# A change to a kernel

A Trainium2 kernel in Tile. Each change is traced through the code before it is run; then its result is given, and at the end why.

## The inputs

From the reference program:

~~~python
D_MODEL = 1024
BATCH = 1
SEQ = 256
DEPTH = 2
GRID_W = 64
CTX_LEN = 256
HEAD_DIM = 64
Q_BLOCK = 128
ROPE_THETA = 10000.0
EPS = 1e-6
N_EVEN = (DEPTH + 1) // 2
N_ODD = DEPTH // 2
A_WIDTH = D_MODEL // 2
A_GROUPS = A_WIDTH // HEAD_DIM
CHUNK = 128
B_HEADS = D_MODEL // (4 * HEAD_DIM)
B_WIDTH = B_HEADS * 2 * HEAD_DIM
E_SPLITS = (A_WIDTH, 2 * A_WIDTH, 2 * A_WIDTH + B_WIDTH, 2 * A_WIDTH + 2 * B_WIDTH)
E_IN = 2 * A_WIDTH + 3 * B_WIDTH
C_HEADS = (D_MODEL // 2) // HEAD_DIM
C_KV_HEADS = 2
C_GROUP = C_HEADS // C_KV_HEADS
C_WIDTH = C_HEADS * HEAD_DIM
C_KV_WIDTH = C_KV_HEADS * HEAD_DIM
D_WIDTH = D_MODEL // 2
D_BLOCKS = D_WIDTH // HEAD_DIM
CONV_W = 4
LRU_C = 8.0
O_SPLITS = (C_WIDTH, C_WIDTH + C_KV_WIDTH, C_WIDTH + 2 * C_KV_WIDTH, C_WIDTH + 2 * C_KV_WIDTH + D_WIDTH)
O_IN = C_WIDTH + 2 * C_KV_WIDTH + 2 * D_WIDTH
FFN_DIM = 2816
N_EXPERTS = 8
TOP_K = 2
kernel_name = 'hybrid_diffusion_gmlp_diffattn_gqa_rglru_moe'
~~~

The reference program's inputs, by name, type and shape:

~~~text
x: float32 [1, 256, 1024]
c: float32 [1, 1024]
ctx: float32 [1, 256, 1024]
c_ctx: float32 [1024]
w_mod: float32 [2, 1024, 6144]
b_mod: float32 [2, 6144]
norm_mix_g: float32 [2, 1024]
norm_ffn_g: float32 [2, 1024]
w_out: float32 [2, 1024, 1024]
e_w_in: float32 [1, 1024, 2560]
a_norm_g: float32 [1, 512]
a_ws: float32 [1, 8, 128, 128]
a_bs: float32 [1, 8, 128]
b_qnorm_g: float32 [1, 64]
b_knorm_g: float32 [1, 64]
b_lq1: float32 [1, 64]
b_lk1: float32 [1, 64]
b_lq2: float32 [1, 64]
b_lk2: float32 [1, 64]
b_subln_g: float32 [1, 128]
ffn_w1: float32 [1, 1024, 2816]
ffn_w3: float32 [1, 1024, 2816]
ffn_w2: float32 [1, 2816, 1024]
o_w_in: float32 [1, 1024, 1792]
c_qnorm_g: float32 [1, 64]
c_knorm_g: float32 [1, 64]
d_conv_w: float32 [1, 4, 512]
d_conv_b: float32 [1, 512]
d_wa: float32 [1, 2, 8, 64, 64]
d_ba: float32 [1, 2, 512]
d_wx: float32 [1, 2, 8, 64, 64]
d_bx: float32 [1, 2, 512]
d_lambda: float32 [1, 2, 512]
router_w: float32 [1, 1024, 8]
router_b: float32 [1, 8]
moe_w1: float32 [1, 8, 1024, 2816]
moe_w3: float32 [1, 8, 1024, 2816]
moe_w2: float32 [1, 8, 2816, 1024]
~~~

## The kernel

This version passes the check below. Parts that the changes do not touch are left out, as marked.

~~~python
import math
from collections import deque
from contextlib import ExitStack, nullcontext
import numpy as np
import concourse.bacc as bacc
import concourse.bass as bass
import concourse.tile as tile
from concourse import mybir
from concourse.bass_utils import run_bass_kernel_spmd
F32 = mybir.dt.float32
F32R = mybir.dt.float32r
I32 = mybir.dt.int32
# ... lines 13 to 17 left out
D = 1024
T = 256
FF = 2816
# ... lines 21 to 27 left out
CAPS = tuple(32 * g for g in GROUPS)
BUNDLES = (
    (((0, 0),) * 4,),
    (tuple((1, g) for g in range(4)), ((1, 4), (2, 0), (2, 1), (2, 2))),
    (((5, 0), (5, 1), (6, 0), (6, 1)),),
    (((3, 0), (3, 1), (3, 2), (4, 0)), ((4, 1), (4, 2), (7, 0), (7, 1))),
)
# ... lines 35 to 40 stand in the diff
    c[:, C_ID:C_ID + 128] = np.eye(128)
    c[:, C_TRI:C_TRI + 128] = np.triu(np.ones((128, 128)), 1)
    c[:, C_IOTA:C_IOTA + 128] = np.arange(128)
    c[:, C_IOTA2:C_IOTA2 + 128] = np.arange(128) % 32
    half = 16
    freqs = np.float32(10000.0) ** (-np.arange(half, dtype=np.float32) / np.float32(half))
    t = np.arange(T)
    cos = np.zeros((T, 64), np.float32)
    sin = np.zeros((T, 64), np.float32)
    for a, pos in enumerate((t // GRID_W, t % GRID_W)):
        ang = pos.astype(np.float32)[:, None] * freqs[None, :]
        for b, sgn in enumerate((1.0, -1.0)):
# ... lines 53 to 68 left out
def layout(inputs):
    a = {n: np.ascontiguousarray(np.asarray(v)) for n, v in inputs.items()}
    wr = a["router_w"][0].reshape(8, 128, NE).transpose(1, 0, 2).reshape(128, 64)
    vec = np.concatenate([a[n].reshape(-1, 128).T for n, _ in SMALL] + [wr], axis=1)
    brow = np.zeros((32, 512), np.float32)
    for q, (l, s) in enumerate(DEFERRED):
        for half in range(2):
            brow[q * 4 + half * 2:q * 4 + half * 2 + 2] = a["b_mod"][l, s * 1024 + half * 512:s * 1024 + half * 512 + 512]
    gone = [n for n, _ in SMALL if n != "norm_ffn_g"] + ["router_w"]
    return {**{n: v for n, v in a.items() if n not in gone}, "vec": np.ascontiguousarray(vec), "brow": brow, "cst": shape_constants()}
FILL = dict(
    k0=((0, 6),), v0=((0, 8),), va0=((0, 7),), ua0=((0, 9), (0, 4), (0, 5)), out0=(),
    ffn=((), ((0, 10),), ((0, 11),), ((1, 0), (1, 4)), ((1, 2), (1, 5)), ((1, 1), (1, 6)), ((1, 3), (1, 7)), ((1, 8), (1, 9)), ((1, 10), (1, 11))),
)
VEC = ((0, 9),)
DEFERRED = ((0, 2), (0, 5), (1, 2), (1, 3), (1, 4), (1, 5))
class Net:
    def __init__(self, tc, I, out):
        self.tc, self.nc, self.I, self.out = tc, tc.nc, I, out
        self.es = ExitStack()
# ... lines 89 to 94 stand in the diff
    def spawn(self, gen, delay=0):
        task = [delay, gen]
        self.tasks.append(task)
        if delay <= 0:
            self.advance(task)
    def advance(self, task):
        try:
# ... lines 102 to 104 left out
    def pump(self, n=1):
        for _ in range(n):
            for task in list(self.tasks):
                task[0] -= 1
                if task[0] <= 0:
                    self.advance(task)
    def drain(self):
        while self.tasks:
            self.pump()
    def pool(self, name, bufs=1, **k):
        return self.tc.tile_pool(name=name, bufs=bufs, reuse_waits="tile", **k)
    def ps(self, name="ps"):
        return self.pp.tile([128, 512], F32, tag="ps", name=name)
    def row(self, name="row", dt=F32):
        return self.rp.tile([128, 512], dt, tag="row", name=name)
    def split(self, hi, lo, src):
        a = self.nc.scalar.activation(hi, src, AF.Copy)
        return a.ins, self.nc.vector.tensor_tensor(lo, src, hi, op=ALU.subtract).ins
    def extra_weights(self, pool, raw, split, last=None):
        if pool is None:
            self.ring = deque(x for x in self.ring if x[0] is self.wp)
            self.xw = None
        else:
            self.ring.extendleft([(pool, "raw", raw)] * raw)
            self.xw = (pool, raw, split)
        self.xend = 1 << 30 if last is None else 1 + max(i for i, w in enumerate(self.plan) if w["key"] == last)
    def wtile(self, kind, dt):
        if kind == "raw":
            pool, tag, bufs = self.ring[0]
            self.ring.rotate(-1)
            return pool.tile([128, 2048], dt, tag=tag, name="raw", bufs=bufs)
        more = 0 if self.xw is None else self.xw[2]
# ... lines 137 to 151 stand in the diff
                for p0, p1, src in w["parts"]:
                    self.load = self.nc.sync.dma_start(w["raw"][p0:p1], src() if callable(src) else src)
            if w["split"] and splits > 0:
                splits -= 1
                if w["hl"] is None:
                    a, b = w["shape"]
                    hi, lo = (self.wtile(k, F32R)[:, 0:a * b].rearrange("p (a b) -> p a b", a=a) for k in ("whi", "wlo"))
                    nc, raw = self.nc, w["raw"]
                    nc.scalar.activation(hi, raw, AF.Copy)
                    n = 0 if self.share is None else int(self.share * b) // 32 * 32
                    nc.vector.tensor_tensor(lo[:, :, n:], raw[:, :, n:], hi[:, :, n:], op=ALU.subtract)
                    if n:
                        nc.gpsimd.tensor_tensor(lo[:, :, :n], raw[:, :, :n], hi[:, :, :n], op=ALU.subtract)
                    w["hl"] = (hi, lo)
    def W(self, key):
        w = self.plan[self.pos]
        assert w["key"] == key, (w["key"], key)
        self.ahead(None, 1 if w["split"] else 0)
        self.pos += 1
        self.last = w["raw"]
        return w["hl"] if w["split"] else w["raw"]
    def mm3(self, o, lh, ll, rh, rl, start, stop):
        mm = self.nc.tensor.matmul
        mm(o, lh, rh, start=start, stop=False)
        mm(o, lh, rl, start=False, stop=False)
        mm(o, ll, rh, start=False, stop=stop)
    def powm(self, out, ss, n):
        g = self.nc.gpsimd
        g.tensor_scalar(out, ss, 1.0 / n, EPS, op0=ALU.mult, op1=ALU.add)
        g.tensor_tensor(out, out, self.mhalf[:, 0:out.shape[-1]] if len(out.shape) == 2 else self.mhalf, op=ALU.pow)
    def setup(self):
        nc, I, es = self.nc, self.I, self.es
        self.cp = es.enter_context(self.pool("const"))
        self.xp = es.enter_context(self.pool("xres"))
        self.wp = es.enter_context(self.pool("weights"))
        self.ring.extend([(self.wp, "raw", 3)] * 3)
        self.mp = es.enter_context(self.pool("small", bufs=2))
        self.dp = es.enter_context(self.pool("dram", space=bass.MemoryType.DRAM))
        self.pp = es.enter_context(self.pool("psum", bufs=8, space=PSUM))
        cp = self.cp
        vec = cp.tile([128, I["vec"].shape[1]], F32, name="vec")
        nc.sync.dma_start(vec, I["vec"])
        self.ahead(2, 0)
# ... lines 195 to 198 left out
        X = self.xp.tile([128, 4, D], F32, name="X")
        self.X = X
        for b in range(4):
            nc.sync.dma_start(X[:, b], I["ctx" if b > 1 else "x"][0, (b % 2) * 128:(b % 2 + 1) * 128])
# ... lines 203 to 210 left out
        self.hs = ExitStack()
# ... lines 212 to 267 left out
        nc, I, cp, cst = self.nc, self.I, self.cp, self.cst
# ... lines 269 to 295 left out
    def plan_mod(self, *chunks):
        for l, ci in chunks:
            for h in range(2):
                src = self.I["w_mod"][l, h * 512:(h + 1) * 512, ci * 512:(ci + 1) * 512]
                self.plan_w(("mod", l, ci, h), src.rearrange("(k p) f -> p k f", p=128), (4, 512), False)
    def mod_chunk(self, l, ci, delay=1):
        nc, I = self.nc, self.I
        s, half = ci // 2, ci % 2
        ps = self.ps("pmod")
        for h in range(2):
            raw = self.W(("mod", l, ci, h))
            for k in range(4):
                nc.tensor.matmul(ps[k * 32:k * 32 + 32], self.cv[:, h * 4 + k], raw[:, k], start=h == 0, stop=h == 1,
                                 tile_position=(0, 32 * k))
        if (l, s) in DEFERRED:
            hi, lo = self.row("mrh", F32R), self.row("mrl", F32R)
# ... lines 312 to 339 left out
    def mod_vec(self, p, l, ci, delay):
        v = self.nc.vector
        s, half = ci // 2, ci % 2
        acc = [p.tile([128, 512], F32, tag="macc", name="macc", bufs=4) for _ in range(1 if l == 1 and s > 1 else 2)]
        for h in range(2):
            raw = self.W(("mod", l, ci, h))
# ... lines 346 to 353 left out
    def mod_sum(self, l, s, half, acc):
        nc = self.nc
        if (l, s) in DEFERRED:
            pr = self.ps("pmr")
            i = 32 - 2 * (DEFERRED.index((l, s)) * 2 + half)
            for j, a in enumerate(acc):
                hi, lo = self.row("mrh", F32R), self.row("mrl", F32R)
# ... lines 361 to 383 left out
    def mod_wide(self, pool, l, s, js=(0,), out=None, col=None):
# ... lines 385 to 389 left out
        for j in js:
            G = pool.tile([128, D], F32, tag="ga", name="ga", bufs=len(js)) if out is None else out
            src = d.rearrange("(a j) f -> j a f", j=2)[j]
            nc.sync.dma_start(G.rearrange("p (a f) -> p a f", a=2), src.partition_broadcast(128))
            Gs.append(G)
        if col is not None:
            src = d.rearrange("(a j) (k p) -> j p a k", j=2, p=128)[0]
# ... lines 397 to 399 left out
    def rms(self, b, scratch):
        nc = self.nc
        ss = self.mp.tile([128, 2], F32, tag="ss", name="ss", bufs=8)
        rs = self.mp.tile([128, 1], F32, tag="rs", name="rs", bufs=8)
# ... lines 404 to 408 left out
    def rstd(self, b, out):
        rs = self.rms(b, out)
        for i, o in enumerate(out):
            self.nc.vector.tensor_scalar(o, self.X[:, b, i * 512:(i + 1) * 512], rs, None, op0=ALU.mult)
    def norm_T(self, l, which, b, xn, k4):
# ... lines 414 to 422 left out
        for i in range(4):
            cs = slice(i * 128, (i + 1) * 128)
# ... lines 425 to 431 left out
        hi, lo = (h[:, ks, b * 128:(b + 1) * 128] for h in self.hT)
        nc.vector.tensor_copy(hi, t3)
        nc.vector.tensor_tensor(lo, t3, hi, op=ALU.subtract)
    def norm_block(self, l, which, b, ready=None):
# ... lines 436 to 442 left out
    def until(self, cond):
        while not cond():
            self.pump()
# ... lines 446 to 449 left out
    def rows_half(self, key, h, ps, blocks, n, w=None):
        nk = 2048 // n
        hi, lo = self.W((key, h)) if w is None else w
# ... lines 453 to 462 left out
        ps = [self.ps() for _ in blocks]
# ... lines 464 to 480 left out
    def head_norm_rope(self, ps, nh, tabs, b, perm=False):
        nc = self.nc
        W = nh * 64
        t1, qn = self.row("t1")[:, 0:W], self.row("qn")[:, 0:W]
        ss = self.mp.tile([128, 8], F32, tag="hss", name="hss", bufs=4)[:, 0:nh]
        rs = self.mp.tile([128, 8], F32, tag="hrs", name="hrs", bufs=4)[:, 0:nh]
        v3 = lambda a: a.rearrange("p (h d) -> p h d", d=64)
        nc.scalar.activation(t1, ps, AF.Square)
        nc.vector.tensor_reduce(ss, v3(t1), axis=AX.X, op=ALU.add)
# ... lines 490 to 513 left out
        nc.scalar.activation(out, ps, AF.Copy, scale=0.5)
# ... lines 515 to 520 left out
        self.nc.vector.tensor_tensor(lo, ps, hi, op=ALU.subtract)
# ... lines 522 to 528 left out
        order = [h * 4 + k for h in halves for k in range(4)]
# ... lines 530 to 535 left out
        def mm(kk, b, ps, w):
            bs = slice(b * 128, (b + 1) * 128)
            self.mm3(ps, yT[0][:, kk, bs], yT[1][:, kk, bs], w[0][:, kk % 4], w[1][:, kk % 4], kk == order[0], kk == order[-1])
        y_tile(order[0])
        y_tile(order[1])
        ps = [self.ps() for _ in blocks]
        for i, kk in enumerate(order):
# ... lines 543 to 575 left out
        Ps, ss = [], []
# ... lines 577 to 593 left out
        PT = self.row("PT")
# ... lines 595 to 608 left out
        nc.vector.tensor_tensor(v3(yb), v3(po), r4.unsqueeze(2).broadcast_to([128, 4, 128]), op=ALU.mult)
        nc.gpsimd.tensor_tensor(v3(yb), v3(yb), self.sub.unsqueeze(1).broadcast_to([128, 4, 128]), op=ALU.mult)
    def startup(self, mp):
        nc = self.nc
        X4 = range(4)
        with self.pool("start") as p:
# ... lines 615 to 653 left out
            self.drain()
# ... lines 655 to 658 left out
            self.drain()
# ... lines 660 to 665 left out
    def layer0_mixer(self):
        nc, I = self.nc, self.I
# ... lines 668 to 671 left out
        ps = self.startup(p)
        with self.pool("mix0b") as p:
# ... lines 674 to 705 left out
                    po = self.ps("po")
# ... lines 707 to 715 left out
                ss = self.mp.tile([128, 1], F32, tag="ss", name="ss", bufs=8)
                rs = self.mp.tile([128, 1], F32, tag="rs", name="rs", bufs=8)
# ... lines 718 to 749 left out
            self.drain()
# ... lines 751 to 765 left out
    def plan_ffn(self):
        I = self.I
        last = FF // 256 - 1
# ... lines 769 to 790 left out
                po = {(f, m): self.ps("ph") for f in range(2) for m in range(2)} if c == 0 else {}
# ... lines 792 to 800 left out
                                po[f, m] = self.ps("ph")
# ... lines 802 to 814 left out
            def down(cs, gs):
                ws = [self.W(("ffn_w2", c)) for c in cs]
                steps = [(g, w, f) for g, w in zip(gs, ws) for f in range(2)]
                for b2 in range(2):
                    py = {(b, n): self.ps("py") for b in (0, 1) for n in (0, 1)}
                    for i, ((gh, gl), w, f) in enumerate(steps):
                        for b in range(2):
                            bs = slice((b2 * 2 + b) * 128, (b2 * 2 + b + 1) * 128)
                            for n in range(2):
                                ns = slice(n * 512, (n + 1) * 512)
                                self.mm3(py[b, n], gh[:, f, bs], gl[:, f, bs], w[0][:, f, ns], w[1][:, f, ns], i == 0, i == len(steps) - 1)
                            self.pump()
                        if b2 == 0 and i == 0:
                            self.ahead()
                    for (b, n), o in py.items():
                        ns = slice(n * 512, (n + 1) * 512)
                        y, x = Y[:, b2 * 2 + b, ns], self.X[:, b2 * 2 + b, ns]
                        if cs[0] == 0:
                            nc.vector.tensor_copy(y, o)
                        elif cs[-1] < last:
                            nc.vector.tensor_tensor(y, y, o, op=ALU.add)
                        else:
                            t = self.row("res")
                            nc.vector.tensor_tensor(t, o, G[b2][:, ns], op=ALU.mult)
                            nc.vector.tensor_tensor(x, x, t, op=ALU.add)
                            if n == 1:
                                self.spawn(self.norm_block(1, 0, b2 * 2 + b, self.ready))
# ... lines 842 to 857 left out
        for m, dst in enumerate((rs, ivs)):
# ... lines 859 to 876 left out
    def lru(self, R, rs, ivs, As, gate, yr):
        nc = self.nc
        for group in LRU_GROUPS:
# ... lines 880 to 883 left out
            for t in group:
                for d, (r, iv, a) in enumerate(zip(rs, ivs, As)):
# ... lines 886 to 888 left out
                    xa, xb, init = a[:, t, 0:256], iv[:, t, 0:256], hc[:, 255:256]
                    if d:
                        va, vb = va[:, ::-1], vb[:, ::-1]
                        xa, xb = xa[:, ::-1], xb[:, ::-1]
# ... lines 893 to 901 left out
    def attend1(self, b, g, po, S, qT, kT, v, yr):
# ... lines 903 to 913 left out
        for n in range(2):
# ... lines 915 to 917 left out
            PT = self.row("PT")
# ... lines 919 to 934 left out
        for nm, c0 in (("q", 0), ("kv", 512), ("xr", 1280), ("g", 768)):
# ... lines 936 to 941 left out
    def layer1_mixer(self, p, yr):
        nc, I = self.nc, self.I
# ... lines 944 to 948 left out
        ready = self.ready
        with ExitStack() as es:
# ... lines 951 to 960 left out
            R = lp.tile([128, 4, 2, 512], F32, name="R")
            rs = [R[:, :, d] for d in range(2)]
# ... lines 963 to 985 left out
            def kv_proj():
                hi, lo = self.W(("kv", 0))
# ... lines 988 to 1000 left out
            def attention():
                while not all((n, b) in ready for n in "qk" for b in range(2 if n == "q" else 4)):
                    yield 1
                for b in range(2):
                    po = self.ps("po")
# ... lines 1006 to 1016 left out
            def xr_proj():
                for c in range(2):
                    hi, lo = self.W(("xr", c))
                    for f in range(2):
                        t = c * 2 + f
                        cs = slice(f * 128, (f + 1) * 128)
# ... lines 1023 to 1036 left out
            def gate_proj():
                for c in range(2):
                    hi, lo = self.W(("g", c))
                    for f in range(2):
                        cs = slice(f * 128, (f + 1) * 128)
# ... lines 1042 to 1056 left out
            self.drain()
    def moe_consts(self, p):
        nc, v = self.nc, self.nc.vector
        AB = p.tile([128, 2, 8], F32, name="AB")
        self.BA = p.tile([128, 2, D], F32, tag="xt", name="BA", bufs=1)
        for i in range(2):
            self.mod_wide(None, 1, 3 + i, out=self.BA[:, i], col=AB[:, i])
        for half in range(2):
            gr = self.row("gr")
            cs = slice(half * 512, (half + 1) * 512)
# ... lines 1067 to 1079 left out
        self.ss = p.tile([128, 2, 2], F32, name="ssr")
# ... lines 1081 to 1096 left out
    def moe_norm(self, b, c):
        nc, v = self.nc, self.nc.vector
        cs = slice(c * 512, (c + 1) * 512)
# ... lines 1100 to 1102 left out
        if c:
            rs = self.mp.tile([128, 1], F32, tag="rs", name="rs", bufs=8)
            nc.gpsimd.tensor_tensor(rs, self.ss[:, b, 0:1], self.ss[:, b, 1:2], op=ALU.add)
            self.powm(rs, rs, D)
# ... lines 1107 to 1110 left out
        xT = self.row("xT")
        nc.scalar.activation(xT, pt, AF.Copy)
        (v if c else nc.gpsimd).tensor_tensor(hr[:, cs], x[:, cs], A2[:, cs], op=ALU.mult)
# ... lines 1114 to 1116 left out
        elif b == 0:
# ... lines 1118 to 1123 left out
        if c:
            v.scalar_tensor_tensor(self.lg[:, b], pl, rs, self.lb, op0=ALU.mult, op1=ALU.add)
            rank = self.rt.tile([128, 1, 8], F32, name=f"rank{b}")
            self.ranks(self.rt, rank, self.lg[:, b:b + 1], 8)
            last = v.tensor_scalar(self.V[:, 4 + b], rank[:, 0], 1.5, None, op0=ALU.is_lt)
            with self.tc.issue_after(last.ins):
                for h in range(2):
                    hs = slice(h * 512, (h + 1) * 512)
                    v.scalar_tensor_tensor(hr[:, hs], hr[:, hs], rs, B2[:, hs], op0=ALU.mult, op1=ALU.add)
    def route(self, p, t, first):
# ... lines 1134 to 1146 left out
        self.slot = p.tile([128, 2, 8], F32, name="slot")
        S = p.tile([128, 8, 8], F32, name="S")
        def slots(r, src):
            v.scalar_tensor_tensor(self.slot[:, :, r], src[:, 2:4, r], 1.0, src[:, 4:6, r], op0=ALU.add, op1=ALU.mult)
            v.tensor_scalar(self.slot[:, :, r], self.slot[:, :, r], -1.0, None, op0=ALU.add)
        slots(slice(0, 1), V)
        first()
# ... lines 1154 to 1160 stand in the diff
            v.tensor_tensor(VR, src[:, :, 1:8].unsqueeze(2).broadcast_to([128, n, 7, 7]), R.unsqueeze(1).broadcast_to([128, n, 7, 7]), op=ALU.mult)
            v.tensor_copy(dst[:, :, 0:1], src[:, :, 0:1])
            v.tensor_reduce(dst[:, :, 1:8], VR, axis=AX.X, op=ALU.add)
        order(6, S[:, 0:6], V)
        over = t.tile([128, 8], F32, name="over")
        v.tensor_tensor(over, S[:, 1], cst[:, C_CAP:C_CAP + 8], op=ALU.is_gt)
        ints = p.tile([128, 17], I32, name="ints")
        v.tensor_copy(ints[:, 0:8], S[:, 0])
        self.eidx = [0] + [nc.values_load(ints[0:1, r:r + 1], engines=(SP,), min_val=0, max_val=NE - 1) for r in range(1, 8)]
        v.tensor_copy(ints[:, 8:16], over)
        v.tensor_reduce(over[:, 0:1], over, axis=AX.X, op=ALU.max)
        v.tensor_copy(ints[:, 16:17], over[:, 0:1])
        self.ints = ints
        slots(slice(1, 8), S)
        mx = t.tile([128, 2], F32, name="mx")
        b8 = lambda a: a.unsqueeze(2).broadcast_to([128, 2, 8])
        v.tensor_reduce(mx, lg, axis=AX.X, op=ALU.max)
# ... lines 1178 to 1180 left out
        v.tensor_reduce(mx, lg, axis=AX.X, op=ALU.add)
        v.reciprocal(mx, mx)
        v.tensor_tensor(gate, lg, b8(mx), op=ALU.mult)
        order(2, S[:, 6:8], gate)
        self.gate_s = S[:, 6:8]
    def dispatch(self, p, quad, X, out):
        nc, v = self.nc, self.nc.vector
        alone = quad[0] == quad[1]
        P = p.tile([128, 2, 128], F32R, tag="P1h", name="P1h", bufs=2)
        runs = []
        for s, (r, g) in enumerate(quad):
            if runs and runs[-1][0] == r:
                runs[-1][3] += 32
            else:
                runs.append([r, 32 * g, 32 * s, 32])
        with self.tc.issue_after(self.after) if self.after is not None else nullcontext():
# ... lines 1197 to 1202 left out
        for m in range(2):
            pg = self.ps("pg")
            for i, (src, b) in enumerate(((self.hh, 0), (self.hl, 0), (self.hh, 1), (self.hl, 1))):
                nc.tensor.matmul(pg, P[:, b], src[:, b, m * 512:(m + 1) * 512], start=i == 0, stop=i == 3)
            g = self.row("g")
            if m:
                v.tensor_copy(g, pg)
            else:
                nc.scalar.activation(g, pg, AF.Copy)
            rows.append(g)
        yield 1
        for m in range(2):
# ... lines 1215 to 1233 stand in the diff
        else:
            for s, (r, _) in enumerate(quad):
                ss = slice(s * 32, s * 32 + 32)
                after = v.tensor_copy(gs[ss], pt[ss, 256 + r:257 + r])
        if self.after is None:
            self.after = after.ins
        out.append((X, PT, gs))
    def moe_src(self, nm, r, rows, cols):
        def src():
            w = self.I[nm][0, 0:1] if r == 0 else self.I[nm][0, bass.ds(self.eidx[r], 1)]
# ... lines 1244 to 1251 stand in the diff
            yield "up", t, 0
# ... lines 1253 to 1339 stand in the diff
                    else:
                        nc.scalar.activation(dst, src, AF.Copy)
# ... lines 1342 to 1417 stand in the diff
            for b in range(2):
                nc.scalar.activation(self.hh[:, b], self.X[:, 2 + b], AF.Copy)
                for h in range(2):
                    hs = slice(h * 512, (h + 1) * 512)
                    last = (nc.vector if b else nc.gpsimd).tensor_tensor(self.hl[:, b, hs], self.X[:, 2 + b, hs], self.hh[:, b, hs].bitcast(F32), op=ALU.subtract)
            zero = []
            def gate2():
# ... lines 1425 to 1439 stand in the diff
                for r in range(NE):
                    over = nc.values_load(self.ints[0:1, 8 + r:9 + r], min_val=0, max_val=1)
# ... lines 1442 to 1449 stand in the diff
        for m in range(2):
            for b in range(2):
                cs = slice(m * 512, (m + 1) * 512)
                self.nc.sync.dma_start(self.out[0, b * 128:(b + 1) * 128, cs], self.X[:, b, cs])
    def build(self):
        nc, I = self.nc, self.I
        w = I["e_w_in"][0]
        self.plan_mod((0, 0))
        self.plan_rows("q0", w[:, 1024:1536], 512)
        q1 = self.plan.pop()
        self.plan_mod((0, 2), (0, 1), (0, 3))
        self.plan.append(q1)
        for nm, c0 in (("k0", 1536), ("v0", 2048), ("va0", 512), ("ua0", 0)):
            self.plan_rows(nm, w[:, c0:c0 + 512], 512)
            self.plan_mod(*FILL[nm])
        self.plan_out(0, (1, 0))
        self.plan_mod(*FILL["out0"])
# ... lines 1467 to 1473 stand in the diff
            ya, yb = self.layer0_mixer()
            self.layer0_out(ya, yb)
        self.ffn0()
        with self.pool("yr", bufs=4) as yp:
            yr = [yp.tile([128, 512], F32, tag="row", name="yr") for _ in range(4)]
            self.share = None
            with self.pool("mix1") as p:
                self.layer1_mixer(p, yr)
            with self.pool("moea") as p, self.pool("ga1") as gp, self.pool("moew") as wx:
                self.pa = p
                self.rows.close()
                self.rp = self.rows.enter_context(self.pool("rows1", bufs=7, side="right"))
                with self.pool("yT1", side="right") as yp1:
                    yT = [yp1.tile([128, 8, 256], F32R, name="y1" + s) for s in "hl"]
# ... lines 1488 to 1491 left out
                    def y_tile(t):
# ... lines 1493 to 1497 left out
                        else:
                            self.split(yT[0][:, t], yT[1][:, t], yr[t // 2][:, (t % 2) * 256:(t % 2 + 1) * 256])
                    self.out_proj(1, y_tile, yT, range(2), (1, 0), G, lambda b, c: self.spawn(self.moe_norm(b, c)))
                    self.drain()
# ... lines 1502 to 1507 left out
def kernel(**inputs):
    arrs = layout(inputs)
    nc = bacc.Bacc("TRN2", target_bir_lowering=False, num_devices=1)
    I = {n: nc.dram_tensor(f"in_{n}_dram", a.shape, mybir.dt.from_np(a.dtype), kind="ExternalInput").ap() for n, a in arrs.items()}
    out = nc.dram_tensor("out_0_dram", (1, T, D), F32, kind="ExternalOutput").ap()
    with tile.TileContext(nc) as tc:
        model(tc, I, out)
    r = run_bass_kernel_spmd(nc, [{f"in_{n}_dram": a for n, a in arrs.items()}], core_ids=[0])
    return np.asarray(r.results[0]["out_0_dram"])
~~~

## The check

Each version is built for the chip and then run in the instruction-level simulator with its race detector on. The run must end, and the outputs must be finite and agree with the reference within bounds. A version can fail by a data race, a semaphore race, a deadlock, NaN or inf, wrong values, a read of memory that it has not written, or a refusal by the build. The simulator fills memory that was never written with NaN and refuses most reads of bytes that still belong to an earlier tile. Tile gives a tile its slot at its first write; tiles of one tag take their slots in the order in which the code first writes them, while other ready work may be reordered; a deadlock over slots is found when the kernel is built.

## Change 1, to the kernel above

~~~diff
--- before.py
+++ after.py
@@ -35,6 +35,7 @@
 LEFT = (7, 3, 5, 3, 1, 2, 1, 1)
 EXTRA = 6
 CHUNKS = ((0, 1024), (1024, 1024), (2048, 768))
+ORDER = (0, 0, 1, 2, 0, 1, 2, 1, 2, 3, 3, 3)
 LRU_GROUPS = ((0, 1), (2, 3))
 def shape_constants():
     c = np.zeros((128, C_N), np.float32)
@@ -89,6 +90,7 @@
         self.cnt = {}
         self.xw = None
         self.ring = deque()
+        self.eidx = None
         self.share = self.after = None
         self.tasks = []
         self.plan, self.pos = [], 0
@@ -137,15 +139,17 @@
         i = self.cnt[kind] = self.cnt.get(kind, -1) + 1
         own = i % (2 + more) < 2
         return (self.wp if own else self.xw[0]).tile([128, 2048], dt, tag=kind, name=kind, bufs=2 if own else more)
-    def plan_w(self, key, src, shape, split=True):
+    def plan_w(self, key, src, shape, split=True, late=False):
         parts = src if isinstance(src, list) else [(0, 128, src)]
-        self.plan.append(dict(key=key, parts=parts, shape=shape, split=split, raw=None, hl=None))
+        self.plan.append(dict(key=key, parts=parts, shape=shape, split=split, late=late, raw=None, hl=None))
     def ahead(self, raws=None, splits=None):
         more = self.xw or (None, 0, 0)
         raws = len(self.ring) if raws is None else raws
         splits = 1 + more[2] if splits is None else splits
         end = self.pos + raws if self.xw is None else min(self.pos + raws, self.xend)
         for w in self.plan[self.pos:end]:
+            if w["late"] and self.eidx is None:
+                break
             if w["raw"] is None:
                 a, b = w["shape"]
                 w["raw"] = self.wtile("raw", F32)[:, 0:a * b].rearrange("p (a b) -> p a b", a=a)
@@ -1154,7 +1158,7 @@
         self.pump(2)
         rk = t.tile([128, 1, 7], F32, name="rk")
         self.ranks(t, rk, V[:, 1:2, 1:8], 7)
-        R = t.tile([128, 7, 7], F32, name="R")
+        R = p.tile([128, 7, 7], F32, tag="eq8", name="R", bufs=1)
         v.tensor_tensor(R, rk.broadcast_to([128, 7, 7]), cst[:, C_E:C_E + 7].unsqueeze(2).broadcast_to([128, 7, 7]), op=ALU.is_equal)
         def order(n, dst, src):
             VR = self.row("VR")[:, 0:n * 49].rearrange("p (n a b) -> p n a b", n=n, a=7)
@@ -1215,19 +1219,20 @@
             pg = self.ps("pgt")
             for k in range(4):
                 nc.tensor.transpose(pg[:, k * 128:(k + 1) * 128], rows[m][:, k * 128:(k + 1) * 128], self.ident)
-            dst = X[:, m * 4:m * 4 + 4].rearrange("p k t -> p (k t)")
+            dst = X[:, m * 4:m * 4 + 4]
+            src = pg.rearrange("p (k t) -> p k t", k=4)[:, :, 0:dst.shape[2]]
             if m:
-                v.tensor_copy(dst, pg)
+                v.tensor_copy(dst, src)
             else:
-                nc.scalar.activation(dst, pg, AF.Copy)
+                nc.scalar.activation(dst, src, AF.Copy)
         yield 1
         pt = self.ps("ptd")
         for b in range(2):
             nc.tensor.transpose(pt[:, b * 128:(b + 1) * 128], P[:, b].bitcast(F32), self.ident)
         for b in range(2):
             nc.tensor.matmul(pt[:, 256:264], P[:, b].bitcast(F32), self.gate_s[:, b], start=b == 0, stop=b == 1)
-        PT = p.tile([128, 2, 128], F32, tag="PT1h", name="PT1h", bufs=4)
-        gs = p.tile([128, 1], F32, tag="gs", name="gs", bufs=4)
+        PT = p.tile([128, 2, 128], F32R, tag="PT1h", name="PT1h", bufs=6)
+        gs = p.tile([128, 1], F32, tag="gs", name="gs", bufs=6)
         v.tensor_copy(PT, pt[:, 0:256].rearrange("p (b t) -> p b t", b=2))
         if len(runs) == 1:
             after = v.tensor_copy(gs, pt[:, 256 + runs[0][0]:257 + runs[0][0]])
@@ -1244,8 +1249,10 @@
             return w[:, rows, cols].rearrange("o (k p) f -> p (o k) f", p=128)
         return src
     @staticmethod
-    def moe_phases(bundles):
-        n = len(bundles) * len(CHUNKS)
+    def moe_steps(order):
+        return [(b, order[:i].count(b)) for i, b in enumerate(order)]
+    @staticmethod
+    def moe_phases(n):
         yield "up", 0, 0
         yield "up", 0, 1
         for t in range(1, n):
@@ -1253,87 +1260,96 @@
             yield "down", t - 1, 0
             yield "up", t, 1
         yield "down", n - 1, 0
-    def plan_moe(self, tag, bundles):
-        for kind, t, m in self.moe_phases(bundles):
-            bundle = bundles[t // len(CHUNKS)]
-            c0, n = CHUNKS[t % len(CHUNKS)]
-            rs = sorted({r for quad in bundle for r, _ in quad})
+    @staticmethod
+    def experts_of(bundle):
+        return sorted({r for quad in bundle for r, _ in quad})
+    def plan_moe(self, tag, bundles, order):
+        steps = self.moe_steps(order)
+        for kind, t, m in self.moe_phases(len(steps)):
+            bundle = bundles[steps[t][0]]
+            c0, n = CHUNKS[steps[t][1]]
             for i in range(4 if kind == "up" else n // 256):
-                for r in rs:
+                for r in self.experts_of(bundle):
                     if kind == "up":
                         src = self.moe_src(("moe_w1", "moe_w3")[m], r, slice(i * 256, (i + 1) * 256), slice(c0, c0 + n))
-                        self.plan_w((tag, kind, t, m, i, r), src, (2, n), False)
+                        self.plan_w((tag, kind, t, m, i, r), src, (2, n), False, r > 0)
                     else:
                         src = self.moe_src("moe_w2", r, slice(c0 + i * 256, c0 + (i + 1) * 256), slice(0, D))
-                        self.plan_w((tag, kind, t, m, i, r), src, (2, D), False)
-    def experts(self, p, tag, bundles, started=None):
+                        self.plan_w((tag, kind, t, m, i, r), src, (2, D), False, r > 0)
+    def experts(self, p, tag, bundles, order, started=None):
         nc, v = self.nc, self.nc.vector
         mm = nc.tensor.matmul
-        nch = len(CHUNKS)
+        steps = self.moe_steps(order)
         ready = {0: started} if started is not None else {}
         acc, st = {}, {}
+        def is_alone(quad):
+            return quad[0] == quad[1]
         def start(b):
-            if b in ready or b >= len(bundles):
-                return
             ready[b] = []
             n = len(bundles[b])
             X = self.pa.tile([128, n, 8, 128], F32, tag="xt" if n > 1 else "xq", name="xt", bufs=1)
             for q, quad in enumerate(bundles[b]):
                 self.spawn(self.dispatch(p, quad, X[:, q], ready[b]))
-        def products(quad, outs, lhs, w, n, first, last):
-            if quad[0] == quad[1]:
-                for s in range(n // 256):
-                    ss = slice(s * 32, s * 32 + 32)
-                    mm(outs[0][ss, 0:256], lhs[:, ss], w[quad[0][0]][:, s * 256:(s + 1) * 256], start=first, stop=last, tile_position=(0, s * 32))
+        def parts(quad, n):
+            if is_alone(quad):
+                return [slice(0, 256)]
+            m = min(n // 2, 512)
+            return [slice(c, c + m) for c in range(0, n, m)]
+        def places(quad, n):
+            return n // 8 if is_alone(quad) else 128
+        def product(bundle, quad, out, lhs, w, cs, first, last):
+            n = cs.stop - cs.start
+            if len(self.experts_of(bundle)) == 1:
+                mm(out[:, 0:n], lhs, w[quad[0][0]][:, cs], start=first, stop=last)
                 return
-            for h in range(len(outs)):
-                cs = slice(h * 512, min(n, h * 512 + 512))
-                if quad[0][0] == quad[3][0]:
-                    mm(outs[h][:, 0:cs.stop - cs.start], lhs, w[quad[0][0]][:, cs], start=first, stop=last)
-                    continue
-                for s, (r, _) in enumerate(quad):
-                    ss = slice(s * 32, s * 32 + 32)
-                    mm(outs[h][ss, 0:cs.stop - cs.start], lhs[:, ss], w[r][:, cs], start=first, stop=last, tile_position=(0, s * 32))
-        def parts(quad, n):
-            return [256] if quad[0] == quad[1] else [min(512, n - c) for c in range(0, n, 512)]
-        def places(quad, n):
-            return n // 8 if quad[0] == quad[1] else 128
-        def experts_of(bundle):
-            return sorted({r for quad in bundle for r, _ in quad})
+            for s, (r, _) in enumerate(quad):
+                ss = slice(s * 32, s * 32 + 32)
+                mm(out[ss, 0:n], lhs[:, ss], w[r][:, cs], start=first, stop=last, tile_position=(0, s * 32))
+        def product_alone(out, lhs, w, n, first, last):
+            for s in range(n // 256):
+                mm(out[s * 32:s * 32 + 32, 0:256], lhs, w[:, s * 256:(s + 1) * 256], start=first, stop=last, tile_position=(0, s * 32))
         def up(t, m):
-            b, (c0, n) = t // nch, CHUNKS[t % nch]
+            b, c = steps[t]
+            n = CHUNKS[c][1]
             bundle = bundles[b]
             ph = [[self.ps("ph") for _ in parts(quad, n)] for quad in bundle]
             for i in range(4):
-                w = {r: self.W((tag, "up", t, m, i, r)) for r in experts_of(bundle)}
+                w = {r: self.W((tag, "up", t, m, i, r)) for r in self.experts_of(bundle)}
                 for k in range(2):
                     kk = i * 2 + k
+                    wk = {r: x[:, k] for r, x in w.items()}
                     for q, quad in enumerate(bundle):
-                        products(quad, ph[q], ready[b][q][0][:, kk], {r: x[:, k] for r, x in w.items()}, n, kk == 0, kk == 7)
+                        lhs = ready[b][q][0][:, kk]
+                        if is_alone(quad):
+                            product_alone(ph[q][0], lhs, wk[quad[0][0]], n, kk == 0, kk == 7)
+                        else:
+                            for h, cs in enumerate(parts(quad, n)):
+                                product(bundle, quad, ph[q][h], lhs, wk, cs, kk == 0, kk == 7)
                         self.pump()
                 self.ahead()
             if m == 0:
                 st[t] = [[p.tile([128, 512], F32, tag="silu", name="silu", bufs=4) for _ in x] for x in ph]
             for q, quad in enumerate(bundle):
-                for h, wd in enumerate(parts(quad, n)):
-                    ps = slice(0, places(quad, n))
+                for h, cs in enumerate(parts(quad, n)):
+                    ps, wd = slice(0, places(quad, n)), cs.stop - cs.start
                     s, o = st[t][q][h][ps, 0:wd], ph[q][h][ps, 0:wd]
                     if m == 0:
                         nc.scalar.activation(s, o, AF.Silu)
                     else:
                         v.tensor_tensor(s, s, o, op=ALU.mult)
         def turn(t):
-            b, (c0, n) = t // nch, CHUNKS[t % nch]
+            b, c = steps[t]
+            n = CHUNKS[c][1]
             hid = []
             for q, quad in enumerate(bundles[b]):
                 g = p.tile([128, 8, 128], F32, tag="gt", name="gt", bufs=2)
                 m = places(quad, n)
-                for h, wd in enumerate(parts(quad, n)):
+                for h, cs in enumerate(parts(quad, n)):
                     pt = self.ps("ptg")
-                    nf = wd // 128
+                    nf = (cs.stop - cs.start) // 128
                     for f in range(nf):
                         nc.tensor.transpose(pt[:, f * m:(f + 1) * m], st[t][q][h][0:m, f * 128:(f + 1) * 128], self.ident[0:m, 0:m])
-                    dst = g[:, h * 4:h * 4 + nf, 0:m]
+                    dst = g[:, h * nf:(h + 1) * nf, 0:m]
                     src = pt[:, 0:nf * m].rearrange("p (f t) -> p f t", f=nf)
                     if h:
                         v.tensor_copy(dst, src)
@@ -1342,76 +1358,125 @@
                     yield 1
                 hid.append(g)
             st[t] = hid
-        def down(t):
-            b, (c0, n) = t // nch, CHUNKS[t % nch]
+        def gated(b, q, y, cs, ps=slice(0, 128)):
+            gs = ready[b][q][2]
+            return v.scalar_tensor_tensor(y[0], y[1], gs[ps], self.G2[ps, cs], op0=ALU.mult, op1=ALU.mult)
+        def scatter(b, ys, h):
+            for b2 in range(2):
+                po = self.ps("po")
+                for q, y in enumerate(ys):
+                    PT = ready[b][q][1][:, b2]
+                    for i, x in enumerate(y):
+                        one = PT if x.dtype == F32R else PT.bitcast(F32)
+                        mm(po, one, x, start=q + i == 0, stop=q + 1 == len(ys) and i + 1 == len(y))
+                x = self.X[:, b2, h * 512:(h + 1) * 512]
+                v.tensor_tensor(x, x, po, op=ALU.add)
+                yield 1
+        def finish(b):
+            bundle = bundles[b]
+            for q, quad in enumerate(bundle):
+                if is_alone(quad):
+                    y, PT = acc[b][q], ready[b][q][1]
+                    for s in range(4):
+                        ss = slice(s * 32, s * 32 + 32)
+                        gated(b, q, (y[ss], y[ss]), slice(s * 256, s * 256 + 256), ss)
+                    yield 2
+                    for b2 in range(2):
+                        for s in range(4):
+                            ss, cs = slice(s * 32, s * 32 + 32), slice(s * 256, s * 256 + 256)
+                            po = self.ps("po")[:, 0:256]
+                            mm(po, PT[ss, b2].bitcast(F32), y[ss], start=True, stop=True, tile_position=(s * 32, 0))
+                            v.tensor_tensor(self.X[:, b2, cs], self.X[:, b2, cs], po, op=ALU.add)
+                        yield 1
+                    return
+            for h in range(2):
+                cs = slice(h * 512, h * 512 + 512)
+                ys = []
+                for q in range(len(bundle)):
+                    y = acc[b][q][:, cs]
+                    gated(b, q, (y, y), cs)
+                    hi, lo = self.row("yh", F32R), self.row("yl", F32R)
+                    self.split(hi, lo, y)
+                    ys.append((hi, lo))
+                yield 2
+                yield from scatter(b, ys, h)
+        def down(t, final):
+            b, c = steps[t]
+            n = CHUNKS[c][1]
             bundle = bundles[b]
             py = [[self.ps("py") for _ in parts(quad, D)] for quad in bundle]
-            for i in range(n // 256):
-                w = {r: self.W((tag, "down", t, 0, i, r)) for r in experts_of(bundle)}
-                for f in range(2):
-                    ff = i * 2 + f
-                    for q, quad in enumerate(bundle):
-                        g = st[t][q]
-                        if quad[0] == quad[1]:
-                            s = ff // 2
-                            lhs = g[:, ff % 2, s * 32:s * 32 + 32]
-                            for s in range(4):
-                                ss = slice(s * 32, s * 32 + 32)
-                                mm(py[q][0][ss, 0:256], lhs, w[quad[0][0]][:, f, s * 256:(s + 1) * 256], start=ff == 0, stop=ff == n // 128 - 1, tile_position=(0, s * 32))
-                        else:
-                            products(quad, py[q], g[:, ff], {r: x[:, f] for r, x in w.items()}, D, ff == 0, ff == n // 128 - 1)
-                        self.pump()
+            ni = n // 256
+            for i in range(ni):
+                w = {r: self.W((tag, "down", t, 0, i, r)) for r in self.experts_of(bundle)}
+                for hs in ((0,), (1,)) if i == ni - 1 else ((0, 1),):
+                    for f in range(2):
+                        ff = i * 2 + f
+                        a, z = ff == 0, ff == n // 128 - 1
+                        wf = {r: x[:, f] for r, x in w.items()}
+                        for q, quad in enumerate(bundle):
+                            g = st[t][q]
+                            if is_alone(quad):
+                                if 0 in hs:
+                                    s = ff // 2 * 32
+                                    product_alone(py[q][0], g[:, ff % 2, s:s + 32], wf[quad[0][0]], D, a, z)
+                            else:
+                                for h in hs:
+                                    product(bundle, quad, py[q][h], g[:, ff], wf, parts(quad, D)[h], a, z)
+                            self.pump()
                 self.ahead()
-            if c0 == 0:
-                acc[b] = [p.tile([128, 2, 512], F32, tag="yacc", name="yacc", bufs=3) for _ in bundle]
+            if final:
+                return py
+            if c == 0:
+                acc[b] = [p.tile([128, 256], F32, tag="yq", name="yacc", bufs=1) if is_alone(quad) else
+                          self.X[:, 2 + q] if b == 1 else p.tile([128, D], F32, tag="yacc", name="yacc", bufs=2)
+                          for q, quad in enumerate(bundle)]
             for q, quad in enumerate(bundle):
-                for h, wd in enumerate(parts(quad, D)):
-                    y, o = acc[b][q][:, h, 0:wd], py[q][h][:, 0:wd]
-                    if c0 == 0:
+                for h, cs in enumerate(parts(quad, D)):
+                    y, o = acc[b][q][:, cs], py[q][h][:, 0:cs.stop - cs.start]
+                    if c == 0:
                         nc.scalar.activation(y, o, AF.Copy)
                     else:
                         v.tensor_tensor(y, y, o, op=ALU.add)
-        def finish(b):
-            for q, quad in enumerate(bundles[b]):
-                _, PT, gs = ready[b][q]
-                y = acc[b][q]
-                if quad[0] == quad[1]:
-                    z = p.tile([128, 2, 512], F32, tag="yacc", name="yacc", bufs=3)
-                    nc.gpsimd.memset(z, 0.0)
-                    for s in range(4):
-                        ss, cs = slice(s * 32, s * 32 + 32), slice(s * 256, s * 256 + 256)
-                        v.scalar_tensor_tensor(z[ss, s // 2, s % 2 * 256:s % 2 * 256 + 256], y[ss, 0, 0:256], gs[ss], self.G2[ss, cs], op0=ALU.mult, op1=ALU.mult)
-                    y = z
-                else:
-                    for m in range(2):
-                        v.scalar_tensor_tensor(y[:, m], y[:, m], gs, self.G2[:, m * 512:(m + 1) * 512], op0=ALU.mult, op1=ALU.mult)
-                yield 2
-                for m in range(2):
-                    for b2 in range(2):
-                        po = self.ps("po")
-                        mm(po, PT[:, b2], y[:, m], start=True, stop=True)
-                        x = self.X[:, b2, m * 512:(m + 1) * 512]
-                        v.tensor_tensor(x, x, po, op=ALU.add)
-                        yield 1
-        start(0)
-        for kind, t, m in self.moe_phases(bundles):
-            b, c = divmod(t, nch)
+        def end(b, py):
+            for h in range(2):
+                cs = slice(h * 512, h * 512 + 512)
+                ys = []
+                for q in range(len(py)):
+                    y = p.tile([128, 512], F32, tag="silu", name="yend", bufs=4)
+                    gated(b, q, (y, py[q][h]), cs)
+                    ys.append((y,))
+                yield from scatter(b, ys, h)
+        def begin(i):
+            if i < len(steps) and steps[i][1] == 0 and steps[i][0] not in ready:
+                start(steps[i][0])
+        begin(0)
+        n = len(steps)
+        for kind, t, m in self.moe_phases(n):
+            b, c = steps[t]
             if kind == "up":
-                if c == 0 and m == 0:
-                    self.until(lambda: len(ready[b]) == len(bundles[b]))
-                if c == 1 and m == 0:
-                    start(b + 1)
+                if m == 0:
+                    if c == 0:
+                        self.until(lambda: len(ready[b]) == len(bundles[b]))
+                    begin(t + 1)
                 up(t, m)
                 if m == 1:
                     self.spawn(turn(t), 1)
             else:
                 self.until(lambda: not isinstance(st[t][0], list))
-                down(t)
-                if c == nch - 1:
+                if t == n - 1:
+                    self.spawn(finish(b))
+                py = down(t, t == n - 1)
+                if t == n - 1:
+                    self.drain()
+                    for _ in end(b, py):
+                        pass
+                elif c == len(CHUNKS) - 1 and t < n - 1:
                     self.spawn(finish(b))
         self.drain()
     def moe(self, gp):
         nc = self.nc
+        self.ring.extendleft([(self.wp, kind, 2) for kind in ("whi", "wlo") for _ in range(2)])
+        self.ahead()
         with self.pool("moeb") as p:
             self.hh = p.tile([128, 2, D], F32R, name="hh")
             self.hl = p.tile([128, 2, D], F32R, name="hl")
@@ -1425,15 +1490,13 @@
                 yield 16
                 self.G2, = self.mod_wide(gp, 1, 5)
             def first():
-                X = self.pa.tile([128, 8, 128], F32, tag="xq", name="xt", bufs=1)
+                X = self.pa.tile([128, 8, 32], F32, tag="xa", name="xa")
                 self.spawn(self.dispatch(p, BUNDLES[0][0], X, zero))
             with self.pool("route") as t:
                 self.route(self.pa, t, first)
             self.spawn(gate2())
-            self.ring.extendleft([(self.wp, kind, 2) for kind in ("whi", "wlo") for _ in range(2)])
-            with self.tc.issue_after(last.ins):
-                self.ahead()
-            self.experts(p, 0, BUNDLES, zero)
+            self.ahead()
+            self.experts(p, 0, BUNDLES, ORDER, zero)
             self.store()
             any_over = nc.values_load(self.ints[0:1, 16:17], min_val=0, max_val=1)
             with self.tc.If(any_over > 0):
@@ -1442,8 +1505,8 @@
                     with self.tc.If(over > 0):
                         bundles = (tuple(tuple((r, g + j) for j in range(4)) for g in range(GROUPS[r], GROUPS[r] + LEFT[r], 4)),)
                         self.after = None
-                        self.plan_moe(1 + r, bundles)
-                        self.experts(p, 1 + r, bundles)
+                        self.plan_moe(1 + r, bundles, (0,) * 3)
+                        self.experts(p, 1 + r, bundles, (0,) * 3)
                 self.store()
             self.extra_weights(None, 0, 0)
     def store(self):
@@ -1467,7 +1530,7 @@
         self.plan_ffn()
         self.plan_in1()
         self.plan_out(1, (1, 0))
-        self.plan_moe(0, BUNDLES)
+        self.plan_moe(0, BUNDLES, ORDER)
         self.setup()
         self.ready0, self.ready = set(), set()
         with ExitStack() as self.es2:
~~~

### Trace

1. The hunks in order.
- `ORDER`: twelve steps (bundle, chunk), bundles 0, 1 and 2 interleaved, ending in 3, 3, 3.
- `self.eidx = None`, `late` in `plan_w`, a `break` in `ahead`: prefetch stops at experts `r > 0` until `route` sets `eidx`.
- `route`: `R` moves to pool `p`, tag `eq8`, `bufs=1`.
- `dispatch`: copy into `X` cut to `dst.shape[2]` columns; `PT` becomes F32R; `PT1h` and `gs` get 6 slots.
- `moe_steps`, `moe_phases(n)`, `experts_of`, `plan_moe`: plan keys follow `ORDER`.
- `parts`, `product`, `product_alone`, `up`, `turn`: column slices, 768 split as 384 + 384; PSUM tag `ps`, tags `silu`, `gt`.
- `gated`, `scatter`, `finish`: rows `yh`, `yl`, PSUM `po`, row-tiled matmuls, updates of `self.X[:, 0:2]`.
- `down`: argument `final`; `acc` from `yq`, `yacc` or `self.X[:, 2 + q]`.
- `end`, `begin`, main loop: last step handled by `finish`, `down`, `drain`, `end`.
- `moe`, `build`: ring extension and `ahead()` move up; tile `xa` of shape [128, 8, 32]; `ORDER` passed on, `(0,) * 3` for overflow.

2. Steps and keys. `order[:i].count(b)` gives t0 (0,0), t1 (0,1), t2 (1,0), t3 (2,0), t4 (0,2), t5 (1,1), t6 (2,1), t7 (1,2), t8 (2,2), t9 (3,0), t10 (3,1), t11 (3,2). Each bundle meets each chunk once. `plan_moe` and `experts` walk the same `moe_phases(12)` and `experts_of`, so the assert in `W` holds. The phases end: up 11 0, down 10, up 11 1, down 11.

3. Early `ahead()`. Does it load an expert before `eidx` exists? `src()` uses `self.I[nm][0, 0:1] if r == 0`, and entries with `r > 0` meet the `break`. Steps t0 and t1 are bundle 0, expert 0 only. `route` sets `eidx` before `experts` calls `W`, so later entries get their raw tile.

4. `R` under tag `eq8` with one slot. `R` is read by `order(6, ...)` and `order(2, ...)`; the only printed `ranks` call in `route` comes before `R` is written. The body of `ranks` and any other user of `eq8` are left out.

5. `dispatch` for bundle 0. `X[:, 0:4]` is [128, 4, 32] and `src` is `pg` viewed [128, 4, 128] cut to 32 columns; shapes agree. `product_alone` takes `lhs = X[:, kk]`, [128, 32], into `out[s*32:s*32+32, 0:256]`. For n = 768 three quadrants are written and `places` is 96. These are column tiles on different quadrants, which the Trainium skill's "PSUM — Partial Sum Buffer" calls independent for the first-matmul clear. For other bundles `dst.shape[2]` is 128 and `lhs[:, ss]` stays in range.

6. Chunk 2, n = 768, shared quads. `parts` gives m = 384, slices 0:384 and 384:768. `turn` has `nf = 3`, writes `g[:, 0:3]` and `g[:, 3:6]`; `down` reads `g[:, ff]` for ff 0 to 5. All six are written. In the last `i` the loop `((0,), (1,))` runs half 0 for both f, then half 1, each in its own `py` bank with `stop` at ff = n // 128 - 1. The lone quad runs only under `0 in hs`, once per f. The accumulation groups are whole.

7. Accumulators. Bundle 1 uses `self.X[:, 2 + q]`, first written at down t2 by `nc.scalar.activation(y, o, AF.Copy)`, after the `hh`/`hl` split read those blocks in program order; `store` reads only b = 0, 1. Tag `yacc` has 2 slots: bundle 2 takes one at down t3, bundle 3 needs two at down t9. The second waits for `finish(2)`, spawned at down t8, whose first half is traced at once and whose second follows after about four pumps in up 9 1. That precedes down t9, so no cycle forms here. Tag `xt` has one slot: `begin(9)` runs at up 8 0, after the last reader of bundle 1's `X` in up 7 1. Tag `xq` holds only bundle 2 in the main path. Six quads are dispatched in all, matching 6 slots of `PT1h` and `gs`.

8. Lone `finish(0)`, spawned at down t4. `y` is `yq`, [128, 256], all 128 partitions written since `places(quad, D)` is 128. Each row-tiled matmul gets a fresh `self.ps("po")`, so no two row tiles share a bank. `gated` pairs `y[ss]`, `gs[ss]`, `self.G2[ss, cs]`, all starting on the same partition. `PT[ss, b2]` selects tokens by slot provided the four groups of `P` repeat; lines 1197 to 1202 that build `P` are left out.

9. The last step, t11, bundle 3. The lines:
`if t == n - 1: self.spawn(finish(b))`, `py = down(t, t == n - 1)`, then `self.drain()` and `end(b, py)`.
Is chunk 2 lost or doubled? `acc[3]` holds chunk 0 (copy at t9) plus chunk 1 (add at t10). `finish(3)` gates and scatters that sum; `down` returns before touching `acc`; `end` gates `py` and scatters chunk 2. The sum is linear, so each chunk is counted once. PSUM: four `py` banks plus `po` tiles stay within 8 while each `po` is drained by its add. Tag `silu`: `st[11]` held all 4 slots, and `until` lets `turn(11)` finish first. `end` takes two slots per h. In `scatter`, `stop` falls on q = 1, i = 0 for `end` and q = 1, i = 1 for `finish`.

10. Operand types. `PT` as F32R is written by a VectorE copy, as `hi` is in `norm_T`; it holds zeros and ones. `one` matches the type of `x`: F32R with `yh`/`yl`, F32 by bitcast with `yend`. `gated` in `end` has one PSUM input and writes SBUF, which is legal. With q = 2 quads `finish` holds four rows across `yield 2`. `dispatch` takes two rows; bundle 3's dispatch, begun at up 8 0, overlaps `finish(1)` spawned at down t7, giving six live rows at the peak before h = 1 reuses slots whose readers are already traced.

11. Overflow branch. `LEFT` gives bundles of one or two quads of one expert, none lone; b = 0, so `yacc` with 2 slots serves. `product` takes the single-expert path and `begin(0)` starts the dispatch. Steps are (0,0), (0,1), (0,2), with the same ending as step 9.

12. Space. `PT1h` grows by 2 KiB per partition, `xa` adds 1 KiB, `yq` 1 KiB; `yacc` drops from 12 KiB to 8 KiB. The net change is about zero and the total cannot be formed from the printed lines.

13. Weighing. No printed line gives a certain fault. The possible ones are a slot cycle among `ps`, `row` and `silu` under the interleaved order, and space. The riskiest new access is the reuse of `self.X[:, 2 + q]` as accumulator, closed by the `hh`/`hl` split reading it earlier and by the `c == 0` copy writing it first. Next is `finish(b)` ahead of the final `down`, closed by `if final: return py`. The version is expected to pass.

Verdict before the run: it passes the check (chance of passing: 66 in 100).

### Result

The version passed the check. It also gave the right result on a Trainium2 chip.

## Why change 1 passed

A near version deadlocked:

~~~text
DeadlockException: Deadlock detected!
Tile xt_6693 (needed by I-6749, InstActivation from kernel.py::1227) is waiting for a slot of tag 'xt' (without tag= or offset=, a tile's tag is its name) of pool 'moea' (bufs=1); all of that tag's slots are held by xt_6459.
Tile P1h_8954 (needed by I-8955, InstTensorScalarPtr from kernel.py::1204) is waiting for a slot of tag 'P1h' (without tag= or offset=, a tile's tag is its name) of pool 'moeb' (bufs=2); all of that tag's slots are held by P1h_6909, P1h_8949.
[cut]
~~~

From that version to this one:

~~~diff
--- before.py
+++ after.py
@@ -1159,5 +1159,5 @@
         rk = t.tile([128, 1, 7], F32, name="rk")
         self.ranks(t, rk, V[:, 1:2, 1:8], 7)
-        R = t.tile([128, 7, 7], F32, name="R")
+        R = p.tile([128, 7, 7], F32, tag="eq8", name="R", bufs=1)
         v.tensor_tensor(R, rk.broadcast_to([128, 7, 7]), cst[:, C_E:C_E + 7].unsqueeze(2).broadcast_to([128, 7, 7]), op=ALU.is_equal)
         def order(n, dst, src):
@@ -1491,5 +1491,5 @@
                 self.G2, = self.mod_wide(gp, 1, 5)
             def first():
-                X = self.pa.tile([128, 8, 32], F32, name="xt")
+                X = self.pa.tile([128, 8, 32], F32, tag="xa", name="xa")
                 self.spawn(self.dispatch(p, BUNDLES[0][0], X, zero))
             with self.pool("route") as t:
~~~

It holds because bundle 0's dispatched tile has a tag of its own: `X = self.pa.tile([128, 8, 32], F32, tag="xa", name="xa")`. The message gives the rule: without `tag=` or `offset=`, a tile's tag is its name. The near version wrote `name="xt"` with no tag, so bundle 0's tile took the one slot of tag 'xt' in pool 'moea' (bufs=1), which `start` also uses for two-quad bundles.

Under `ORDER`, bundle 0's `X` is last read in `up` at step 4, while `begin(t + 1)` at step 1 dispatches bundle 1, and its `up` at step 2 stands ahead of step 4 on TensorE. Bundle 1's copy `nc.scalar.activation(dst, src, AF.Copy)` needs the slot; the slot frees only after step 4, which follows matmuls needing that copy. That fits "xt_6693 ... held by xt_6459", likely bundles 1 and 0. The P1h wait is likely downstream of the stalled dispatch.

The kernel before the change shared `xq` between bundles 0 and 2 safely, since bundle 0 finished before bundle 2 began. Interleaving ends that, so reusing `xq` would likely cycle too (not run). With `xa`, the only hand-over of tag `xt` between bundles of the main run is from bundle 1 (last read at step 7) to bundle 3 (begun at step 8). `BA` in `moe_consts` also carries `tag="xt"`, and the overflow bundles of two quads use it after the main run. The other changed line, `R`, concerns tag `eq8`, which the printed part of the message does not name.

The trace in hindsight. Step 7 decided it: it checked the hand-over of `xt` from bundle 1 to bundle 3 and that `xq` serves bundle 2 alone, but did not ask why `xa` needs a separate tag, which is the line the near version lacked.

Step 12 holds: "`PT1h` grows by 2 KiB ... `yacc` drops from 12 KiB to 8 KiB. The net change is about zero" counts correctly (+2, +1, +1, −4 = 0) and leaves out only small items: two more `gs` slots, and `R` moving to `pa`, 196 bytes unless `eq8` is already larger. These do not change "about zero".

Steps 4 and 8 rested on left-out lines (`ranks`, `P`). Step 10's "six live rows" is a miscount: bundle 3 has two quads, so two dispatches of two rows each are spawned at up 8 0, and an overlap with the four rows of `finish(1)` would make eight. The overlap itself is doubtful, because `up` 8 0 and `down` 7 pump 24 times before `finish(1)` is spawned, though the left-out lines of `dispatch` could hold further yields. The result settles space and the slot cycles among `ps`, `row` and `silu`.

To carry over. When a change interleaves steps so that tiles live longer, list for each one-slot tag, including tags taken from `name=`, the last read of each holder and the first write of the next, and check that the last read comes first in the traced order.
